# A change to a kernel

A Trainium2 kernel in raw Bass. Each change is traced through the code before it is run; then its result is given, and at the end why.

## The inputs

From the reference program:

~~~python
D_MODEL = 1024
BATCH = 1
SEQ = 512
DEPTH = 2
CHUNK = 64
Q_BLOCK = 128
A_HEADS = 8
A_HEAD_DIM = 64
A_WIDTH = A_HEADS * A_HEAD_DIM
IDX_HEADS = 8
IDX_DIM = 64
TOPK_MAX = 256
B_HEADS = 8
B_Q_LORA = 384
B_KV_LORA = 256
B_NOPE = 64
B_ROPE = 32
B_QK = B_NOPE + B_ROPE
B_V = 64
B_WIDTH = B_HEADS * B_V
ROPE_BASE = 10000.0
REL_BUCKETS = 32
REL_MAX_DIST = 128
D_FF = 2816
CONV_W = 3
EPS = 1e-6
IN_SIZES = (A_WIDTH, A_WIDTH, A_WIDTH,
            IDX_HEADS * IDX_DIM, IDX_DIM, IDX_HEADS,
            B_Q_LORA, B_KV_LORA, B_ROPE,
            D_MODEL, D_MODEL)
IN_COLS = 3 * A_WIDTH + IDX_HEADS * IDX_DIM + IDX_DIM + IDX_HEADS + B_Q_LORA + B_KV_LORA + B_ROPE + 2 * D_MODEL
DEPTH_2 = 1
HEAD_DIM = 64
DIL_PATTERNS = ((128, 1), (512, 4), (2048, 16))
DIL_BLOCK = 128
B_KV_HEADS = 2
B_GROUP = B_HEADS // B_KV_HEADS
CMP_LEN = 32
CMP_STRIDE = 16
CMP_HIDDEN = 128
SEL_BLOCK = 64
SEL_TOPN = 16
SEL_Q_CHUNK = 64
CMP_OVERLAP = (1.0, 2.0, 2.0, 2.0, 1.0)
WIN_LEN = 512
def setup_inputs(seed=0):
    out = dict(first_inputs(seed))
    for name, value in second_inputs(seed + 1).items():
        if name != "x":
            out[name + "_2"] = value
    return out
def setup_inputs(seed=0):
    import zlib
    import numpy as np
    out = dict(_drawn_inputs(seed))
    spreads = {}
    factors = {'rel_bias': 4.186,
     'norm_mix': 2.941,
     'a_q_norm': 8.0,
     'a_k_norm': 8.0,
     'b_cq_norm': 8.0,
     'b_ckv_norm': 8.0,
     'b_q_norm': 8.0,
     'b_k_norm': 8.0,
     'b_gate': 8.0,
     'conv_b': 4.359,
     'norm1_g_2': 8.0,
     'rel_bias_2': 5.532,
     'cmp_k_b1_2': 23.528,
     'cmp_v_b1_2': 64.0,
     'norm2_g_2': 4.819,
     'norm_f_g_2': 7.439}
    for name, (base, spread) in spreads.items():
        noise = np.random.default_rng([zlib.crc32(name.encode()), seed]).standard_normal(out[name].shape)
        drawn = base * np.exp(spread * noise) if base else spread * noise
        out[name] = jnp.asarray(drawn.astype(out[name].dtype))
    for name, factor in factors.items():
        out[name] = (out[name] * factor).astype(out[name].dtype)
    return out
~~~

## The kernel

This version passes the check below. Parts that the changes do not touch are left out, as marked.

~~~python
from contextlib import ExitStack
import numpy as np
import concourse.bass as bass
from concourse import mybir
F32 = mybir.dt.float32
F32R = mybir.dt.float32r
ALU = mybir.AluOpType
ACT = mybir.ActivationFunctionType
P = 128
S = 512
D = 1024
DC = D // P
LAYERS = 2
HEADS = 8
HD = 64
# ... lines 16 to 18 left out
QK, ROPE = 96, 32
FF = 2816
FC = FF // P
QB = S // P
# ... lines 23 to 29 left out
WT = 8
RING = 4
SPLIT = 2
HALVES = ((0, 12), (12, 10))
ARENA = 62
WIN = 2 * P * 2 + P
# ... lines 36 to 56 left out
C_ONE = 128
# ... lines 58 to 61 left out
C_EPS = C_VALID + 1
C_PERM = C_EPS + 1
C_COS = C_PERM + P
# ... lines 65 to 74 stand in the diff
INDEX = [(b, h) for b in range(1, QB) for h in range(HEADS)]
BESIDE_INDEX = [("cq", 0), ("cq", 1), ("cq", 2), ("ckv", 0), ("ckv", 1), ("qa", 0), ("qa", 1), ("qa", 2), ("qa", 3)]
INDEX_COUNT = (4, 4, 2, 2, 2, 2, 2, 3, 3)
# ... lines 78 to 83 left out
ROW_NORMS = ("lat", "b", "qk")
ROW_STAT = dict(lat=1, qk=0, b=1)
SPREADS_B = [(k, c) for c in range(4) for k in ("qn", "kn", "qr", "kr") if c < 2 or k[1] == "n"]
# ... lines 87 to 103 stand in the diff
        t += gates + projections if j else projections + gates
    t += [(("out", j), "v") for j in range(DC)]
    for part, (first, n) in enumerate(HALVES):
        t += [(("up", j), "v") for j in range(2 * first, 2 * (first + n))]
        t += [(("down", part, j), "v") for j in range(DC)]
# ... lines 109 to 118 stand in the diff
    t += [(("out", j), "v") for j in range(DC)]
    for part, (first, n) in enumerate(HALVES):
        for j in range(first, first + n):
# ... lines 122 to 136 left out
MIX, FFN = 0, 1
# ... lines 138 to 152 left out
class Section:
    def __init__(self, sem, name, passes, tiles, items):
        self.items = items
# ... lines 156 to 158 left out
        for n, (key, eng) in enumerate(tiles):
# ... lines 160 to 166 left out
        self.groups = len([0 for n in range(self.pairs) if closes(items[2 * n])])
        self.tile_done = sem(name + "tile_done")
        self.taken = {"v": sem(name + "tile_taken_v"), "a": sem(name + "tile_taken_a")}
# ... lines 170 to 177 left out
    def tile_no(self, key):
        return self.index[key]
    def wait_done(self, eng, L, key):
        eng.wait_ge(self.tile_done, L * self.tiles + self.index[key] + 1)
    def wait_taken(self, eng, L, key):
        who, c = self.release[self.index[key]]
        eng.wait_ge(self.taken[who], L * self.count[who] + c)
def cols(ap, first, n=1):
    return ap[:, first:first + n]
def two_blocks_kernel(nc, x_t, stream, par1, par2, consts, rows32, rows8, tables, spread, out_t, rows, scratch):
    with ExitStack() as ctx:
        def sb(name, shape, dt=F32):
            return ctx.enter_context(nc.sbuf_tensor(name, shape, dt))
        def sem(name):
            return ctx.enter_context(nc.semaphore(name))
        ring = sb("weight_ring", [P, RING, WT * P])
        w_hi = sb("w_hi", [P, SPLIT, WT * P], F32R)
        w_lo = sb("w_lo", [P, SPLIT, WT * P], F32R)
        x = sb("x", [P, DC, S])
        cst = sb("cst", [P, C_N])
# ... lines 198 to 205 left out
        work = sb("work", [P, 6, S])
# ... lines 207 to 212 left out
        psum = [ctx.enter_context(nc.psum_tensor(f"out_tile{i}", [P, S], F32)) for i in range(4)]
        turn = [ctx.enter_context(nc.psum_tensor(f"turned{i}", [P, S], F32)) for i in range(2)]
        stat = [ctx.enter_context(nc.psum_tensor(f"stat{i}", [P, S], F32)) for i in range(2)]
        def chunks(first, n):
            return arena[:, first:first + n, :]
        def parts(hi, lo, step=1):
            def at(k, cols=slice(0, S), rows=slice(0, P)):
# ... lines 220 to 222 left out
        qa, ka, va, vb = chunks(0, 4), chunks(4, 4), chunks(8, 4), chunks(12, 4)
        h_mix = parts(24, 54)
        qn, qr, kn, kr = chunks(16, 4), chunks(20, 2), chunks(32, 4), chunks(22, 2)
        turned1 = chunks(54, 2 * SLOTS)
        strips = chunks(24, 8)
        qi, ki = chunks(32, 4), chunks(36, 1)
        misc, kr_all = chunks(37, 1), chunks(38, 1)
        rows_hi = arena_r[:, 39, :]
        cq, ckv = parts(40, 43), parts(46, 48)
# ... lines 232 to 241 left out
        aq, ak, av, bq = chunks(0, 4), chunks(4, 4), chunks(8, 4), chunks(12, 4)
        kc, vc = parts(32, 34), parts(36, 38)
# ... lines 244 to 246 left out
        ksl, kw, v2 = chunks(47, 2), chunks(49, 2), chunks(51, 2)
# ... lines 248 to 256 left out
        ones = cols(cst, C_ONE, P)
# ... lines 258 to 260 left out
        wi = small[:, 0:32].rearrange("p (b h) -> p b h", h=HEADS)
        negmax, rsum, rinv = small[:, 32:40], small[:, 40:48], small[:, 48:56]
        top8 = small[:, 56:64]
        A = Section(sem, "one_", LAYERS, plan_first(), ITEMS_1)
        B = Section(sem, "two_", 1, plan_second(), ITEMS_2)
        norms = Norms(sem)
        landed = [sem(f"weights_landed{i}") for i in range(RING)]
# ... lines 268 to 280 left out
        strips_ready = sem("strips_ready")
        maskb_ready = sem("maskb_ready")
# ... lines 283 to 288 stand in the diff
        row_square = sem("row_square")
        row_used = sem("row_used")
# ... lines 291 to 303 left out
        weights_hi = sem("weights_hi")
        weights_split = sem("weights_split")
# ... lines 306 to 325 left out
        def plain(eng):
            eng.sem_inc(waited, 1)
        @block.sync
        def _(sp):
            total = LAYERS * W1_TILES + W2_TILES
            for i in range(XPARTS):
                part = slice(i * DC // XPARTS, (i + 1) * DC // XPARTS)
                sp.dma_start(x[:, part, :], x_t[:, part, :]).then_inc(load_x[i], 16)
                if i == 1:
                    sp.dma_start(cst[:, 0:C_COS], consts[:, 0:C_COS]).then_inc(load_first, 16)
# ... lines 336 to 350 left out
        def _(pe):
            state = {"block": 0, "begin": False}
            def matmul(out, lhs, rhs, start, stop, **kw):
                for n, (l, r) in enumerate(((lhs[1], rhs[0]), (lhs[0], rhs[1]), (lhs[0], rhs[0]))):
                    ins = pe.matmul(out, l, r, start=start and n == 0, stop=stop and n == 2, **kw)
                    if state["begin"]:
                        ins.then_inc(weights_begun, 1)
                        state["begin"] = False
                return ins
            def stage(sec, L, tiles, base):
                def weight(i=None, per=0, wide=1):
                    b = state["block"]
                    state["block"] += wide
                    n, at = b // WT, slice(b % WT * P, (b % WT + wide) * P)
# ... lines 365 to 377 left out
                def linear(key, rhs, nk, m=P, ready=None, signal=h_ready):
                    ps = bank(key)
                    for k in range(nk):
                        w = weight()
                        if ready is not None:
                            pe.wait_ge(signal, ready + (k + 1))
                        ins = matmul(ps[0:m, :], (w[0][:, 0:m], w[1][:, 0:m]), rhs(k), start=(k == 0), stop=(k == nk - 1))
                    ins.then_inc(sec.tile_done, 1)
                def linear_pair(keys, rhs, nk, ready=None, signal=h_ready, beside={}, used=False):
                    banks = [bank(key) for key in keys]
                    for k in range(nk):
                        if k in beside:
                            beside[k]()
                        for ps in banks:
                            w = weight()
                            if ready is not None and ps is banks[0]:
                                pe.wait_ge(signal, ready + (k + 1))
                            ins = matmul(ps[:, :], w, rhs(k), start=(k == 0), stop=(k == nk - 1))
                            if k == nk - 1:
                                ins.then_inc(sec.tile_done, 1)
                        if used and k < nk - 1:
                            ins.then_inc(h_used, 1)
                def token_major(name, lhs, nk, width=S, beside=None):
                    for k in range(nk):
                        if beside is not None and k in beside:
                            beside[k]()
                        w = weight(wide=4)
                        for b in range(QB):
                            ps = bank((name, b)) if k == 0 else psum[sec.tile_no((name, b)) % 4]
                            ins = matmul(ps[:, 0:width], lhs(k, slice(b * P, (b + 1) * P)), [part[:, 0:width] for part in w], start=(k == 0),
                                         stop=(k == nk - 1))
                            if k == nk - 1:
                                ins.then_inc(sec.tile_done, 1)
# ... lines 411 to 440 left out
                def spread_rows(key, norm):
# ... lines 442 to 449 left out
                    for rows, start in ((rows_hi, True), (rows_lo, False)):
                        g = slice(64 * c, 64 * c + 64) if kind in ("qr", "kr") else slice(32 * c, 32 * c + 4)
                        at = dict(ka=P, kn=P, qr=2 * P, kr=3 * P).get(kind, 0)
# ... lines 453 to 456 left out
                def attention(score, values, turned, keys, beside={}):
                    items, group = sec.items, 0
                    for i in range(sec.pairs + LAG_PV):
# ... lines 460 to 465 left out
                        if LAG_TURN <= i < sec.pairs + LAG_TURN:
                            for n in (2 * (i - LAG_TURN), 2 * (i - LAG_TURN) + 1):
# ... lines 468 to 470 left out
                                for k in range(keys(items[n])[0]):
                                    width = keys(items[n])[1]
# ... lines 473 to 475 left out
                        if i >= LAG_PV:
                            m = i - LAG_PV
                            pair = items[2 * m:2 * m + 2]
                            _, _, b = pair[0]
                            pe.wait_ge(sec.turn_taken, L * sec.turns + 2 * m + 2)
                            if opens(pair[0]) and group >= 2:
                                pe.wait_ge(sec.pv_taken, L * sec.groups + group - 1)
                            nk, width = keys(pair[0])
# ... lines 484 to 503 left out
            with pe.Fori(0, LAYERS) as L:
                state["block"] = 0
                weight, bank, lines, token_major, norm_sum, attention, linear_tiles, sums = stage(A, L, W1_TILES, 0)
                linear, linear_pair = lines
                latent_sums, head_sums, rope_sums, spread_rows = sums
                linear_pair((("qi", 0), ("qi", 1)), h_mix, DC, ready=L * 5 * DC, beside={2: lambda: norm_sum(L, MIX)},
# ... lines 510 to 517 stand in the diff
                for b in range(QB):
# ... lines 519 to 525 stand in the diff
                        latent_sums("cq", QLC, 0)
                    for q in index_batch(n):
                        b, h = INDEX[q]
                        r = slice(h % 2 * HD, h % 2 * HD + HD)
                        pe.matmul(bank(("idx", b, h))[:, 0:(b + 1) * P], qi[r, h // 2, b * P:(b + 1) * P],
                                  ki[r, 0, 0:(b + 1) * P], start=True, stop=True).then_inc(A.tile_done, 1)
# ... lines 532 to 535 left out
                    if key == ("qa", 3):
                        spread_rows("ckv", "lat")
                for key, lhs in ((("krr",), ident), (("krp",), perm)):
# ... lines 539 to 545 stand in the diff
                for r in range(2):
                    linear(("uqr", r), cq, QLC)
                head_sums("qa", 2, 0, True, False)
# ... lines 549 to 583 left out
                def pads_over():
                    A.wait_done(pe, L, ("vb", QB - 1))
                    for _ in range(W1_BLOCKS["pad"] // WT):
# ... lines 587 to 593 stand in the diff
                    plain(pe)
                def values_over():
                    A.wait_taken(pe, L, ("vb", QB - 1))
                    plain(pe)
                def score1(banks, pair):
                    kind, h, b = pair[0]
                    keys, queries = slice(0, (b + 1) * P), slice(b * P, (b + 1) * P)
                    if kind == "b":
# ... lines 602 to 605 left out
                        for e in range(2):
                            at = (h + e) % 4 * ROPE
# ... lines 608 to 619 left out
                    if (h, b) == (0, 1):
                        pe.wait_ge(selected, L * (QB - 1) + QB - 1)
# ... lines 622 to 639 left out
                for part, (first, n) in enumerate(HALVES):
                    n0 = A.tile_no(("up", 2 * first))
                    v0, at = A.release[n0][1], state["block"]
# ... lines 643 to 647 left out
                    with pe.Fori(1 - part, n // 2) as i:
                        for s in (0, 2):
                            pe.wait_ge(A.taken["v"], L * A.count["v"] + i * 4 + (v0 + s - 3))
# ... lines 651 to 660 left out
                pe.wait_ge(A.taken["a"], L * A.count["a"] + A.count["a"])
                pe.wait_ge(A.taken["v"], L * A.count["v"] + A.count["v"] - 2)
                pe.wait_ge(A.turn_taken, L * A.turns + A.turns)
            state["block"] = 0
            weight, bank, lines, token_major, norm_sum, attention, linear_tiles, _ = stage(B, 0, 0, LAYERS * W1_TILES)
# ... lines 666 to 679 stand in the diff
                    matmul(ps[:, 0:64].rearrange("p (g n) -> p g n", n=32), w, both(src, at), start=(k == 0), stop=False,
                           skip_group_check=True)
# ... lines 682 to 687 stand in the diff
            matmul(ps[:, 0:64], w2k, gelu(0, slice(0, 64)), start=True, stop=True).then_inc(B.tile_done, 1)
            ps = bank(("vcmp",))
            pe.wait_ge(gelu_done, 2)
            for g in range(2):
                ins = matmul(ps[:, g * HD:(g + 1) * HD], gelu(1, slice(g * 32, g * 32 + P)), [w[:, 0:HD] for w in w2v],
# ... lines 693 to 702 stand in the diff
            token_major("av", h_mix, DC)
            for c in range(4):
                linear(("bq", c), h_mix, DC)
            B.wait_taken(pe, 0, ("bq", 3))
            B.wait_taken(pe, 0, ("vcmp",))
# ... lines 708 to 735 left out
            for part, (first, n) in enumerate(HALVES):
                n0 = B.tile_no(("gate", first))
                v0, a0, at = B.release[n0 + 1][1] - 1, B.release[n0][1] - 1, state["block"]
                pe.wait_ge(B.taken["v"], v0)
# ... lines 740 to 744 left out
                with pe.Fori(1 - part, n // 2) as i:
                    for s in (0, 2):
                        pe.wait_ge(B.taken["a"], i * 2 + (a0 + s // 2 - 1))
                        pe.wait_ge(B.taken["v"], i * 2 + (v0 + s // 2 - 1))
# ... lines 749 to 759 left out
        def _(act):
# ... lines 761 to 769 left out
            def load_strips(dst, t, signal):
                act.wait_ge(rows_out, 16 * (t + 1))
                row = P * (WIN - 1)
                src = bass.AP(tensor=scratch.tensor, offset=t * HEADS * row + P - 1,
# ... lines 774 to 807 left out
            def norm_upper(base, dst, used=None, last=None):
                for k in range(DC):
# ... lines 810 to 815 left out
                    act.activation(dst(k)[0], turn[k % 2][:, :], ACT.Copy).then_inc(normed_hi, 1)
            def p1col(L, c):
                return p1[:, bass.ds(L * PC_N + c, 1)]
            def take(sec, L, key, dst, rows=P):
                act.activation(dst, psum[sec.tile_no(key) % 4][0:rows, :], ACT.Copy).then_inc(sec.taken["a"], 1)
            def attention(sec, L, turned, width):
                items = sec.items
                for n in range(len(items) + 2 * LAG_TURN):
                    if n < len(items):
                        sec.wait_taken(act, L, ("score",) + items[n])
# ... lines 826 to 829 left out
                    if n >= 2 * LAG_TURN:
# ... lines 831 to 834 left out
                        act.wait_ge(sec.turn_done, L * len(items) + m + 1)
# ... lines 836 to 850 left out
            with act.Fori(0, LAYERS) as L:
                def take_tile(key, dst, rows=P):
                    A.wait_done(act, L, key)
                    take(A, L, key, dst, rows)
                def square_and_take(key, dst):
                    A.wait_done(act, L, key)
                    row_square_of(L, key, psum[A.tile_no(key) % 4][:, :])
                    take(A, L, key, dst)
                root(L, MIX)
# ... lines 860 to 867 stand in the diff
                        count = L * (QLC + KVLC) + m * QLC + k + 1
                        act.wait_ge(latent_raw, count)
                        act.activation(dst(k)[0], latent_bank(name, k), ACT.Copy).then_inc(latent_hi, 1)
# ... lines 871 to 884 left out
                for r in range(2):
                    A.wait_done(act, L, ("uqr", r))
                    act.activation(qr[:, r, :], psum[A.tile_no(("uqr", r)) % 4][:, :], ACT.Copy).then_inc(rope_raw, 1)
# ... lines 888 to 901 left out
                for b in range(QB):
                    take_tile(("va", b), va[:, b, :])
# ... lines 904 to 913 stand in the diff
                norm_upper(L * 3 * DC + DC, h_ffn)
                for j in range(DC):
                    for g, name in ((1, "gb"), (0, "ga")):
# ... lines 917 to 920 left out
                        act.activation(work[:, 2 * (j % 2) + g, :], psum[A.tile_no((name, j)) % 4][:, :], ACT.Sigmoid,
                                       bias=p1[:, bass.ds(c, 1)]).then_inc(A.taken["a"], 1)
# ... lines 923 to 930 left out
                for part, (first, n) in enumerate(HALVES):
                    n0 = A.tile_no(("up", 2 * first))
                    v0 = A.release[n0][1]
                    with act.Fori(0, n // 2) as i:
                        for s in range(4):
# ... lines 936 to 940 left out
                            if s >= 2:
                                g = 2 * (s - 2) + 1
                                act.wait_ge(A.taken["v"], L * A.count["v"] + i * 4 + (v0 + g))
                                act.activation(work[:, s + 2, :], work[:, g, :], ACT.Silu).then_inc(silu_done, 1)
# ... lines 945 to 950 left out
            norm_upper(LAYERS * 3 * DC, h_mix, LAYERS * 2 * (DC - 1), lambda: B.wait_done(act, 0, ("aq", 1)))
# ... lines 952 to 957 left out
            B.wait_done(act, 0, ("kcmp",))
            act.activation(k_cmp[:, 0, 0:64], psum[B.tile_no(("kcmp",)) % 4][:, 0:64], ACT.Copy)\
               .then_inc(B.taken["a"], 1)
            B.wait_done(act, 0, ("vcmp",))
            act.activation(v_cmp[0:NCMP, 0, 0:P], psum[B.tile_no(("vcmp",)) % 4][0:NCMP, 0:P], ACT.Copy)\
# ... lines 963 to 992 left out
        def _(dve):
            def took(ins, sec):
                ins.then_inc(sec.taken["v"], 1)
            def tile(sec, L, key):
                sec.wait_done(dve, L, key)
                return psum[sec.tile_no(key) % 4]
# ... lines 999 to 1057 left out
                    took(dve.tensor_tensor(qi[:, c, :], tile(A, L, ("qi", c))[:, :], scale, ALU.mult), A)
# ... lines 1059 to 1078 left out
            def attention(sec, L, bias, width, gate, target, beside):
                items, group = sec.items, 0
                for i in range(sec.pairs + LAG_PV):
# ... lines 1082 to 1091 left out
                    if 1 <= i <= sec.pairs:
# ... lines 1093 to 1098 left out
                        if kind == "cmp" and b == 0:
                            dve.drain()
                            ins = dve.tensor_tensor(rinv[:, c:c + 2], rinv[:, c:c + 2],
# ... lines 1102 to 1109 left out
                    if i >= LAG_PV and closes(items[2 * (i - LAG_PV)]):
                        m = i - LAG_PV
                        kind, h, _ = items[2 * m]
                        dve.wait_ge(sec.pv_done, L * sec.pairs + m + 1)
                        split(stat[group % 2][:, :], target(kind, h // 2)).then_inc(sec.pv_taken, 1)
# ... lines 1115 to 1138 left out
            for twice in range(2):
                dve.tensor_tensor(pos[:, 1, :, twice], p2[:, P2_POS:P2_POS + 16], pos[:, 0, :, twice].bitcast(F32),
                                  ALU.subtract)
            with dve.Fori(0, LAYERS) as L:
# ... lines 1143 to 1148 stand in the diff
                def add_index(n):
                    for q in index_batch(n):
                        b, h = INDEX[q]
# ... lines 1152 to 1180 left out
                def latent_input(name, n, column, dst):
                    m, factor = ("cq", "ckv").index(name), spread_wait(L, name)
                    for k in range(n + 1):
                        if k < n:
# ... lines 1185 to 1187 left out
                            ins = dve.scalar_tensor_tensor(out=latent_bank(name, k), in0=chunk, scalar=p1col(L, column + k),
# ... lines 1189 to 1193 left out
                        if k >= 1:
                            hi, lo = dst(k - 1)
                            dve.wait_ge(latent_hi, L * (QLC + KVLC) + m * QLC + k)
                            ins = dve.tensor_tensor(lo, latent_bank(name, k - 1), hi.bitcast(F32), ALU.subtract)
# ... lines 1198 to 1227 left out
                def apply_two(keys, count):
                    for name, c in keys:
                        dst = buffers[name][:, c, :]
# ... lines 1231 to 1252 left out
                for j in range(DC):
# ... lines 1254 to 1262 left out
                    split(work[:, 4, :], merged(j)).then_inc(merged_done, 1)
# ... lines 1264 to 1297 left out
                    ps = tile(B, 0, ("aq", c))[:, :]
                    took(dve.scalar_tensor_tensor(out=aq[:, c, :], in0=ps, scalar=-HD ** -0.5, in1=scale, op0=ALU.mult,
                                                  op1=ALU.mult), B)
            scale = inverse_root(LAYERS, MIX)
            norm_input(LAYERS * 3 * DC, lambda k: cols(p1, LAYERS * PC_N + k), scale, h_mix, scale_queries)
# ... lines 1303 to 1323 stand in the diff
                cb = work[:, e, 200:201]
                dve.tensor_tensor(cb, ps[:, 64:65], cols(p2, b1), ALU.add)
# ... lines 1326 to 1334 left out
                dve.tensor_scalar(th, th, 1.0, 0.5, ALU.add, ALU.mult)
                dve.drain()
# ... lines 1337 to 1345 stand in the diff
                took(dve.tensor_copy(gates[:, b, :], ps[:, 256:280]), B)
            for c in range(2, 4):
                took(dve.tensor_scalar(aq[:, c, :], tile(B, 0, ("aq", c))[:, :], -HD ** -0.5, None, ALU.mult), B)
            for c in range(4):
                took(dve.tensor_copy(ak[:, c, :], tile(B, 0, ("ak", c))[:, :]), B)
            for b in range(QB):
                took(dve.tensor_copy(av[:, b, :], tile(B, 0, ("av", b))[:, :]), B)
            for c in range(4):
                took(dve.tensor_scalar(bq[:, c, :], tile(B, 0, ("bq", c))[:, :], -HD ** -0.5, None, ALU.mult), B)
# ... lines 1355 to 1359 left out
            def gate2(item):
# ... lines 1361 to 1363 left out
                at = 3 * h + ("cmp", "sel", "win").index(kind)
# ... lines 1365 to 1377 left out
            for part, (first, n) in enumerate(HALVES):
                n0 = B.tile_no(("gate", first))
                a0 = B.release[n0][1] - 1
                with dve.Fori(0, n // 2) as i:
                    for s in (1, 3):
                        dve.wait_ge(B.tile_done, i * 4 + (n0 + s + 1))
                        dve.wait_ge(B.taken["a"], i * 2 + (a0 + s // 2 + 1))
# ... lines 1385 to 1390 left out
            last = inverse_root(LAYERS + 1, MIX)
            for k in range(DC):
                dve.scalar_tensor_tensor(out=arena[:, k, :], in0=x[:, k, :], scalar=cols(p2, P2_NF + k),
                                         in1=last, op0=ALU.mult, op1=ALU.mult)\
# ... lines 1395 to 1414 stand in the diff
            def normalise(sec, L, n, gate):
                kind, h, b = sec.items[n]
                pool.wait_ge(sec.inverse_ready, L * sec.pairs + n // 2 + 1)
                plain(pool)
# ... lines 1419 to 1425 stand in the diff
            pool.wait_ge(load_first, 16)
            with pool.Fori(0, LAYERS) as L:
# ... lines 1428 to 1434 left out
                pool.wait_ge(maskb_ready, L * 2 + 1)
                plain(pool)
                pool.memset(maskb[0:64, S - 64:S], BIG).then_inc(maskb_ready, 1)
                for n in range(early, before):
                    split_tile(*place(n))
                for n in range(before, go_on):
                    pool.wait_ge(landed[n % RING], place(n)[2])
                    pool.sem_inc(weights_hi, 1)
                    pool.sem_inc(weights_split, 1)
                for n in range(0, A.turns, 2):
# ... lines 1445 to 1448 left out
                    if n == A.turns // 4 + 2:
                        pool.wait_ge(strips_in, L * 16 + 16)
                        plain(pool)
                        pool.memset(strips[0:64, :, S - 64:S], BIG).then_inc(strips_ready, 1)
                    normalise(A, L, n, None)
# ... lines 1454 to 1465 stand in the diff
                    normalise(B, 0, n, None)
                    continue
# ... lines 1468 to 1470 left out
                at = 3 * h + ("cmp", "sel", "win").index(kind)
# ... lines 1472 to 1493 left out
    for half in range(2):
# ... lines 1495 to 1532 left out
def _blocks(w, order="col", width=P):
    k = w.shape[0] // P
    n = -(-w.shape[1] // width)
    out = np.zeros((n, k, P, P), w.dtype)
    for j in range(n):
        part = w[:, j * width:(j + 1) * width]
        out[j, :, :, :part.shape[1]] = part.reshape(k, P, part.shape[1])
    if order == "row":
        out = out.transpose(1, 0, 2, 3)
    return out.reshape(n * k, P, P)
def _paired(blocks, k):
    first = blocks[:2 * k].reshape(2, k, P, P).transpose(1, 0, 2, 3).reshape(-1, P, P)
    return np.concatenate([first, blocks[2 * k:]])
# ... lines 1546 to 1554 left out
    for at, n in HALVES:
# ... lines 1556 to 1559 left out
def _twice(w):
    return np.concatenate([w, w], axis=1)
def _columns(v):
    return v.reshape(-1, P).T
def _stream(a):
    parts = []
    for l in range(LAYERS):
        z = a["w_in"][l]
# ... lines 1568 to 1575 stand in the diff
        parts += [_blocks(ukv[:, :, 0].reshape(KVL, -1)), np.zeros((W1_BLOCKS["fill"], P, P), z.dtype)]
        parts += [_blocks(ka), _blocks(va, "row"), _blocks(ukv[:, :, 1].reshape(KVL, -1), "row")]
        parts += [np.zeros((W1_BLOCKS["pad"], P, P), z.dtype)]
        parts += [_merge(_blocks(a["w_proj_a"][l]), _blocks(a["w_proj_b"][l]), _blocks(ga), _blocks(gb))]
        up = a["w_up"][l]
        parts += [_paired(_blocks(a["w_out"][l]), DC)] + _ffn(up[:, :FF], up[:, FF:], a["w_down"][l])
# ... lines 1582 to 1593 stand in the diff
    b = np.concatenate(parts)
    assert b.shape[0] == WT * (LAYERS * W1_TILES + W2_TILES)
    return np.ascontiguousarray(b.reshape(-1, WT, P, P).transpose(0, 2, 1, 3)).reshape(-1, P, WT * P)
def _parameters(a):
    p = np.zeros((P, LAYERS, PC_N), np.float32)
    for l in range(LAYERS):
# ... lines 1600 to 1605 left out
        for gain, plain, turned in ((a["b_q_norm"][l], PC_BQ, PC_BQR), (a["b_k_norm"][l], PC_BK, PC_BKR)):
            q[:, plain], q[:, turned] = np.tile(gain[:HD], 2), np.tile(gain[HD:], 4)
# ... lines 1608 to 1617 left out
def kernel(**inputs):
# ... lines 1619 to 1638 left out
    scratch = nc.dram_tensor("bias_rows", (3, HEADS, P * (WIN - 1)), F32, kind="Internal").ap()
    rows = nc.dram_tensor("bias_kept", (3 * HEADS, WIN), F32, kind="Internal").ap()
# ... lines 1641 to 1644 left out
~~~

## The check

Each version is built for the chip and then run in the instruction-level simulator with its race detector on. The run must end, and the outputs must be finite and agree with the reference within bounds. A version can fail by a data race, a semaphore race, a deadlock, NaN or inf, wrong values, a read of memory that it has not written, or a refusal by the build. The simulator fills memory that was never written with NaN and refuses most reads of bytes that still belong to an earlier tile.

## Change 1, to the kernel above

~~~diff
--- before.py
+++ after.py
@@ -65,10 +65,10 @@
 C_SIN = C_COS + S
 C_CMP = C_SIN + S
 C_N = C_CMP + QB * 32
-W1_BLOCKS = dict(qi=32, misc=8, ki=8, cq=24, ckv=16, qa=32, uqr=6, uqn=12, kn=8, fill=6, ka=32, va=32, vb=8, pad=16, merge=192,
+W1_BLOCKS = dict(qi=32, misc=8, cq=24, ckv=16, qa=32, uqr=6, uqn=12, kn=8, fill=6, ka=32, va=32, vb=8, pad=24, merge=192,
                  out=64, up=352, down=176)
 W1_TILES = sum(W1_BLOCKS.values()) // WT
-W2_BLOCKS = dict(aq0=16, kc=16, vc=16, w1=32, w2=2, padw=6, ksl=16, kw=16, v2=32, aq=16, ak=32, av=32, bq=32, out=64,
+W2_BLOCKS = dict(aq0=16, kc=8, vc=8, ksl=8, kw=8, w1=32, v2=32, w2=2, padw=6, aq=16, ak=32, av=32, bq=32, out=64,
                  up=352, down=176, pad=8)
 W2_TILES = sum(W2_BLOCKS.values()) // WT
 assert W1_TILES % RING == 0 and W2_TILES % RING == 0
@@ -87,17 +87,19 @@
 SPREADS_A = [(k, c) for c in range(4) for k in ("qa", "ka")]
 SPREADS = ["cq", "ckv"] + SPREADS_B + SPREADS_A
 SPREAD_AT = {k: n for n, k in enumerate(SPREADS)}
+NONE = 3
+V2 = 2 * P + 24
 def index_batch(n):
     return range(sum(INDEX_COUNT[:n]), sum(INDEX_COUNT[:n + 1]))
 def plan_first():
-    t = [(("qi", c), "v" if c < 2 else "a") for c in range(4)] + [(("misc",), "a"), (("ki",), "a"), (("wi",), "v")]
+    t = [(("qi", c), "v" if c < 2 else "a") for c in range(4)] + [(("misc",), "a"), (("wi",), "v")]
     for n, key in enumerate(BESIDE_INDEX):
         t += [(key, "a")] + [(("idx",) + INDEX[q], "v") for q in index_batch(n)]
     t += [(("krr",), "v"), (("krp",), "v")] + [(("uqr", r), "v") for r in range(2)]
     t += [(("qn", 0), "a")] + [(("qp", r), "v") for r in range(2)] + [(("qn", c), "a") for c in range(1, 4)]
     t += [(("kn", c), "a") for c in range(4)] + [(("ka", c), "a") for c in range(4)]
     t += [(("va", b), "a") for b in range(QB)] + [(("vb", b), "a") for b in range(QB)]
-    t += [(("none", n), "a") for n in range(2)]
+    t += [(("none", n), "a") for n in range(NONE)]
     t += attention_tiles(ITEMS_1)
     for j in range(DC):
         projections, gates = [(("pb", j), "v"), (("pa", j), "v")], [(("gb", j), "a"), (("ga", j), "a")]
@@ -109,10 +111,8 @@
     return t
 def plan_second():
     t = [(("aq", c), "v") for c in range(2)]
-    t += [(("kc", g), "v") for g in range(2)] + [(("vc", g), "v") for g in range(2)]
-    t += [(("hk",), "v"), (("hv",), "v"), (("kcmp",), "a"), (("vcmp",), "a")]
-    t += [(("ksl", g), "v") for g in range(2)] + [(("kw", g), "v") for g in range(2)]
-    t += [(("v2", b), "v") for b in range(QB)]
+    t += [((name,), "v") for name in ("kc", "vc", "ksl", "kw", "hk", "hv")]
+    t += [(("v2", b), "v") for b in range(QB)] + [(("kcmp",), "a"), (("vcmp",), "a")]
     t += [(("aq", c), "v") for c in range(2, 4)] + [(("ak", c), "v") for c in range(4)]
     t += [(("av", b), "v") for b in range(QB)] + [(("bq", c), "v") for c in range(4)]
     t += attention_tiles(ITEMS_2)
@@ -283,6 +283,8 @@
         latent_raw = sem("latent_raw")
         latent_hi = sem("latent_hi")
         index_relu = sem("index_relu")
+        index_keys = sem("index_keys")
+        blocks_ready = sem("blocks_ready")
         selected = sem("selected")
         rope_raw = sem("rope_raw")
         rope_ready = sem("rope_ready")
@@ -510,8 +512,7 @@
                             used=True)
                 pe.wait_ge(rows_ready, len(bias_parts))
                 linear_pair((("qi", 2), ("qi", 3)), h_mix, DC, ready=L * 5 * DC + DC)
-                linear(("misc",), h_mix, DC, m=96)
-                linear(("ki",), h_mix, DC)
+                linear(("misc",), h_mix, DC)
                 ps = bank(("wi",))
                 A.wait_taken(pe, L, ("misc",))
                 plain(pe)
@@ -519,7 +520,7 @@
                     ins = pe.transpose(ps[:, b * 32:(b + 1) * 32], misc[0:32, 0, b * P:(b + 1) * P], ident[0:32, 0:32])
                 ins.then_inc(A.tile_done, 1)
                 A.wait_taken(pe, L, ("qi", 1))
-                A.wait_taken(pe, L, ("ki",))
+                pe.wait_ge(index_keys, L + 1)
                 for n, key in enumerate(BESIDE_INDEX):
                     linear(key, h_mix, DC)
                     if key == ("ckv", 0):
@@ -539,7 +540,7 @@
                     ps = bank(key)
                     plain(pe)
                     for i in range(4):
-                        ins = pe.matmul(ps[32 * i:32 * i + 32, :], lhs[64:96, 64:96], misc[64:96, 0, :], start=True,
+                        ins = pe.matmul(ps[32 * i:32 * i + 32, :], lhs[32:64, 32:64], misc[32:64, 0, :], start=True,
                                         stop=True)
                     ins.then_inc(A.tile_done, 1)
                 pe.wait_ge(latent_ready, L * 2 + 1)
@@ -587,7 +588,7 @@
                         weight(wide=WT)
                         state["begin"] = False
                         pe.nop().then_inc(weights_begun, 1)
-                    for _ in range(2):
+                    for _ in range(NONE):
                         pe.nop().then_inc(A.tile_done, 1)
                 def spreads_over():
                     pe.wait_ge(spread_taken, L * len(SPREADS) + len(SPREADS))
@@ -666,14 +667,14 @@
             linear, linear_pair = lines
             linear_pair((("aq", 0), ("aq", 1)), h_mix, DC, ready=LAYERS * 5 * DC,
                         beside={2: lambda: norm_sum(LAYERS, MIX)}, used=True)
-            linear_pair((("kc", 0), ("kc", 1)), h_mix, DC, ready=LAYERS * 5 * DC + DC)
-            for g in range(2):
-                linear(("vc", g), h_mix, DC)
+            linear_pair((("kc",), ("vc",)), h_mix, DC, ready=LAYERS * 5 * DC + DC)
+            for name in ("ksl", "kw"):
+                linear((name,), h_mix, DC)
             def both(src, at):
                 return [arena_r[:, first:first + 2, at:at + 32] for first in src]
-            for key, src, last in ((("hk",), (32, 34), ("kc", 1)), (("hv",), (36, 38), ("vc", 1))):
+            for n, (key, src) in enumerate(((("hk",), (32, 34)), (("hv",), (36, 38)))):
                 ps = bank(key)
-                B.wait_taken(pe, 0, last)
+                pe.wait_ge(blocks_ready, n + 1)
                 for k in range(16):
                     w = weight()
                     at = 2 * k % 16 * 32 + 2 * k // 16
@@ -682,6 +683,7 @@
                     ins = matmul(ps[:, 64:66], w, (pos[:, 0, k, :], pos[:, 1, k, :]), start=False, stop=(k == 15),
                                  skip_group_check=True)
                 ins.then_inc(B.tile_done, 1)
+            token_major("v2", h_mix, DC, V2)
             w2k, w2v = weight(), weight()
             ps = bank(("kcmp",))
             pe.wait_ge(gelu_done, 1)
@@ -693,10 +695,6 @@
                              start=True, stop=True)
             ins.then_inc(B.tile_done, 1)
             weight(wide=W2_BLOCKS["padw"])
-            for name in ("ksl", "kw"):
-                for g in range(2):
-                    linear((name, g), h_mix, DC)
-            token_major("v2", h_mix, DC, 2 * P + 24)
             for name, first in (("aq", 2), ("ak", 0)):
                 for c in range(first, 4):
                     linear((name, c), h_mix, DC)
@@ -860,8 +858,10 @@
                 norm_upper(L * 3 * DC, h_mix, L * 2 * (DC - 1), lambda: A.wait_done(act, L, ("qi", 1)))
                 for c in range(2, 4):
                     take_tile(("qi", c), qi[:, c, :])
-                take_tile(("misc",), misc[0:96, 0, :], 96)
-                take_tile(("ki",), ki[:, 0, :])
+                A.wait_done(act, L, ("misc",))
+                both = psum[A.tile_no(("misc",)) % 4]
+                act.activation(misc[0:HD, 0, :], both[0:HD, :], ACT.Copy)
+                act.activation(ki[HD:P, 0, :], both[HD:P, :], ACT.Copy).then_inc(A.taken["a"], 1)
                 def latent_upper(name, n, dst):
                     m = ("cq", "ckv").index(name)
                     for k in range(n):
@@ -904,10 +904,10 @@
                 load_strips(strips, 0, strips_in)
                 for b in range(QB):
                     take_tile(("vb", b), vb[:, b, :])
-                A.wait_done(act, L, ("none", 1))
+                A.wait_done(act, L, ("none", NONE - 1))
                 A.wait_taken(act, L, ("vb", QB - 1))
                 plain(act)
-                for _ in range(2):
+                for _ in range(NONE):
                     act.sem_inc(A.taken["a"], 1)
                 attention(A, L, turned1, lambda item: (item[2] + 1) * P)
                 load_table(ACT.Sigmoid)
@@ -1143,6 +1143,9 @@
                 scale = inverse_root(L, MIX)
                 norm_input(L * 3 * DC, lambda k: p1col(L, PC_MIX + k), scale, h_mix,
                            lambda kept: scale_index_queries(L, kept), mix_rstd[:, 0, :])
+                A.wait_taken(dve, L, ("misc",))
+                plain(dve)
+                dve.tensor_copy(ki[0:HD, 0, :], ki[HD:P, 0, :]).then_inc(index_keys, 1)
                 weights = tile(A, L, ("wi",))[:, 0:QB * 32].rearrange("p (b h) -> p b h", h=32)[:, :, 0:HEADS]
                 took(dve.tensor_scalar(wi, weights, HEADS ** -0.5 * HD ** -0.5, None, ALU.mult), A)
                 dve.drain()
@@ -1303,21 +1306,35 @@
             for e in range(2):
                 for part in gelu(e):
                     dve.memset(part.bitcast(F32), 0.0)
-            for name, buf in (("kc", kc), ("vc", vc)):
+            lower, upper = slice(0, HD), slice(HD, P)
+            def both_halves(name, dst):
+                ps = tile(B, 0, (name,))
+                for g, half in enumerate((lower, upper)):
+                    for to in (lower, upper):
+                        ins = dve.tensor_copy(dst(g)[to], ps[half, :])
+                took(ins, B)
+            def split_blocks(buf, src):
                 for g in range(2):
-                    ps = tile(B, 0, (name, g))
                     places = []
                     for part in buf(g):
                         part = part.rearrange("p (r n) -> p r n", n=32)
                         places.append([part[0:HD], part[HD:P, 0:15, :], part[HD:P, 15:16, 0:31]])
-                    src = ps[:, :].rearrange("p (n r) -> p r n", r=16)
-                    sources = [src[0:HD], src[HD:P, 1:16, :], src[HD:P, 0:1, 1:32]]
+                    tokens = src(g).rearrange("p (n r) -> p r n", r=16)
+                    sources = [tokens[0:HD], tokens[HD:P, 1:16, :], tokens[HD:P, 0:1, 1:32]]
                     for p, q in zip(places[0], sources):
                         dve.tensor_copy(p, q)
                     dve.drain()
-                    for n, (p, h, q) in enumerate(zip(places[1], places[0], sources)):
+                    for p, h, q in zip(places[1], places[0], sources):
                         ins = dve.tensor_tensor(p, q, h.bitcast(F32), ALU.subtract)
-                    took(ins, B)
+                ins.then_inc(blocks_ready, 1)
+            both_halves("kc", lambda g: work[:, g, :])
+            both_halves("vc", lambda g: work[:, 2 + g, :])
+            dve.drain()
+            split_blocks(kc, lambda g: work[:, g, :])
+            both_halves("ksl", lambda g: ksl[:, g, :])
+            both_halves("kw", lambda g: kw[:, g, :])
+            split_blocks(vc, lambda g: work[:, 2 + g, :])
+            dve.drain()
             for e, (key, b1) in enumerate(((("hk",), P2_B1K), (("hv",), P2_B1V))):
                 ps = tile(B, 0, key)
                 u, t, th = (work[:, e, c:c + 64] for c in (0, 64, 128))
@@ -1337,9 +1354,6 @@
                 dve.tensor_tensor(t, th, u, ALU.mult)
                 dve.drain()
                 split(t, gelu(e, slice(0, 64))).then_inc(gelu_done, 1)
-            for name, buf in (("ksl", ksl), ("kw", kw)):
-                for g in range(2):
-                    took(dve.tensor_copy(buf[:, g, :], tile(B, 0, (name, g))[:, :]), B)
             for b in range(QB):
                 ps = tile(B, 0, ("v2", b))
                 dve.tensor_copy(v2[:, b // 2, b % 2 * 256:b % 2 * 256 + 256], ps[:, 0:256])
@@ -1395,20 +1409,27 @@
                    .then_inc(out_ready, 1)
         @block.gpsimd
         def _(pool):
-            def split_upper(number, s, arrived, begun=None):
+            whole, values, two = (WT, P), (WT // 4, V2), (2, P)
+            def blocks_of(tile, used):
+                n, width = used
+                space = WT * P // n if used == values else P
+                return tile.rearrange("p (w c) -> p w c", c=space)[:, 0:n, 0:width]
+            def split_upper(number, s, arrived, begun=None, used=whole):
                 pool.wait_ge(landed[s], arrived)
                 pool.wait_ge(weights_begun, (number if begun is None else begun) + 1)
                 plain(pool)
-                pool.tensor_tensor(w_hi[:, s % SPLIT, :].rearrange("p (w c) -> p w c", c=P),
-                                   ring[:, s, :].rearrange("p (w c) -> p w c", c=P),
-                                   ones.unsqueeze(1).to_broadcast([P, WT, P]), ALU.mult).then_inc(weights_hi, 1)
-            def split_lower(number, s):
+                n, width = used
+                pool.tensor_tensor(blocks_of(w_hi[:, s % SPLIT, :], used), blocks_of(ring[:, s, :], used),
+                                   cols(cst, C_ONE).unsqueeze(1).to_broadcast([P, n, width]), ALU.mult)\
+                    .then_inc(weights_hi, 1)
+            def split_lower(number, s, used=whole):
                 pool.wait_ge(weights_hi, number + 1)
-                pool.tensor_tensor(w_lo[:, s % SPLIT, :], ring[:, s, :], w_hi[:, s % SPLIT, :].bitcast(F32),
-                                   ALU.subtract).then_inc(weights_split, 1)
-            def split_tile(number, s, arrived):
-                split_upper(number, s, arrived)
-                split_lower(number, s)
+                pool.tensor_tensor(blocks_of(w_lo[:, s % SPLIT, :], used), blocks_of(ring[:, s, :], used),
+                                   blocks_of(w_hi[:, s % SPLIT, :].bitcast(F32), used), ALU.subtract)\
+                    .then_inc(weights_split, 1)
+            def split_tile(number, s, arrived, used=whole):
+                split_upper(number, s, arrived, used=used)
+                split_lower(number, s, used)
             def group(number, turn):
                 for s in range(RING):
                     split_tile(number + s, s, turn * 16 + 16)
@@ -1419,7 +1440,7 @@
                 part = prob(n, NCMP if kind == "cmp" else (b + 1) * P)
                 pool.tensor_scalar(part, part, rinv[:, n % 8:n % 8 + 1], 1.0 if gate is None else gate, ALU.mult,
                                    ALU.mult).then_inc(sec.prob_even, 1)
-            before = -(-sum(W1_BLOCKS[k] for k in ("qi", "misc", "ki", "cq", "ckv", "qa", "ka", "va", "uqr", "uqn", "kn", "fill", "vb")) // WT)
+            before = -(-sum(W1_BLOCKS[k] for k in ("qi", "misc", "cq", "ckv", "qa", "ka", "va", "uqr", "uqn", "kn", "fill", "vb")) // WT)
             pads = W1_BLOCKS["pad"] // WT
             early, go_on = before // RING * RING, before + pads
             assert go_on % RING == RING - SPLIT
@@ -1454,12 +1475,15 @@
                 with pool.Fori((go_on + SPLIT) // RING, W1_TILES // RING) as i:
                     group(L * W1_TILES + i * RING, L * (W1_TILES // RING) + i)
             first, last = LAYERS * W1_TILES, LAYERS * W1_TILES + W2_TILES - W2_BLOCKS["pad"] // WT
-            ready = first + sum(W2_BLOCKS[k] for k in ("aq0", "kc", "vc", "w1", "w2", "padw", "ksl", "kw", "v2", "aq", "ak", "av",
+            ready = first + sum(W2_BLOCKS[k] for k in ("aq0", "kc", "vc", "ksl", "kw", "w1", "v2", "w2", "padw", "aq", "ak", "av",
                                                        "bq")) // WT + 1
-            with pool.Fori(first // RING, ready // RING) as i:
-                group(i * RING, i)
-            for n in range(ready // RING * RING, ready):
-                split_tile(n, n % RING, 16 * (n // RING + 1))
+            at, used = 0, {}
+            for k, blocks in W2_BLOCKS.items():
+                for n in range(at // WT, (at + blocks) // WT if k != "w2" else at // WT + 1):
+                    used[first + n] = values if k == "v2" else two if k == "w2" else whole
+                at += blocks
+            for n in range(first, ready):
+                split_tile(n, n % RING, 16 * (n // RING + 1), used[n])
             for n in range(0, B.turns, 2):
                 kind, h, b = B.items[n]
                 if kind == "A":
@@ -1568,8 +1592,8 @@
         sizes = (512, 512, 512, 512, 64, 8, QL, KVL, ROPE, D, D)
         qa, ka, va, qi, ki, wi, cq, ckv, kr, ga, gb = np.split(z, np.cumsum(sizes)[:-1], axis=1)
         mixed = np.zeros((D, P), z.dtype)
-        mixed[:, 0:8], mixed[:, 64:96] = wi, kr
-        parts += [_paired(_blocks(qi[:, :2 * P]), DC), _paired(_blocks(qi[:, 2 * P:]), DC), _blocks(mixed), _blocks(_twice(ki)), _blocks(cq), _blocks(ckv), _blocks(qa)]
+        mixed[:, 0:8], mixed[:, 32:64], mixed[:, 64:128] = wi, kr, ki
+        parts += [_paired(_blocks(qi[:, :2 * P]), DC), _paired(_blocks(qi[:, 2 * P:]), DC), _blocks(mixed), _blocks(cq), _blocks(ckv), _blocks(qa)]
         uq = a["b_w_uq"][l].reshape(QL, HEADS, QK)
         parts += [_blocks(uq[:, :, HD:].reshape(QL, -1)), _blocks(uq[:, :, :HD].reshape(QL, -1))]
         ukv = a["b_w_ukv"][l].reshape(KVL, HEADS, 2, HD)
@@ -1582,12 +1606,11 @@
     z = a["w_in_2"][0]
     sizes = (512, 512, 512, 512, 128, 128, 128, 128, 128, 128, 24)
     aq, ak, av, bq, kc, vc, ksl, vsl, kw, vw, gl = np.split(z, np.cumsum(sizes)[:-1], axis=1)
-    def groups(w):
-        return np.concatenate([_blocks(_twice(w[:, g * HD:(g + 1) * HD])) for g in range(2)])
     w2k, w2v = a["cmp_k_w2_2"][0], a["cmp_v_w2_2"][0]
-    parts += [_paired(_blocks(aq[:, :2 * P]), DC), _paired(groups(kc), DC), groups(vc), a["cmp_k_w1_2"][0].reshape(16, P, P), a["cmp_v_w1_2"][0].reshape(16, P, P)]
+    parts += [_paired(_blocks(aq[:, :2 * P]), DC), _paired(_blocks(np.concatenate([kc, vc], axis=1)), DC)]
+    parts += [_blocks(ksl), _blocks(kw), a["cmp_k_w1_2"][0].reshape(16, P, P), a["cmp_v_w1_2"][0].reshape(16, P, P)]
+    parts += [_blocks(np.concatenate([vsl, vw, gl, np.zeros((D, P), z.dtype)], axis=1), "row")]
     parts += [_twice(w2k)[None], _twice(w2v)[None], np.zeros((W2_BLOCKS["padw"], P, P), z.dtype)]
-    parts += [groups(ksl), groups(kw), _blocks(np.concatenate([vsl, vw, gl, np.zeros((D, P), z.dtype)], axis=1), "row")]
     parts += [_blocks(aq[:, 2 * P:]), _blocks(ak), _blocks(av, "row"), _blocks(bq), _paired(_blocks(np.roll(a["w_out_2"][0], -D // 2, axis=0)), DC)]
     parts += _ffn(a["w_gate_2"][0], a["w_up_2"][0], a["w_down_2"][0])
     parts += [np.zeros((W2_BLOCKS["pad"], P, P), z.dtype)]
~~~

### Trace

1. Hunks in order.
   - Block tables: `ki` dropped, `pad` 16 to 24; W2 reordered, with `kc`, `vc`, `ksl`, `kw` at 8 blocks each.
   - Plans: the `ki` tile goes, `none` becomes 3; the second plan has one tile per name, with `v2` before `kcmp`.
   - Semaphores `index_keys` and `blocks_ready` are added.
   - PE: `misc` at m=128, a wait on `index_keys`, `krr`/`krp` on rows 32:64, three nops, second-section order, `token_major` moved.
   - ACT: `misc` split into `misc[0:64]` and `ki[64:128]`; three increments.
   - DVE: copy of `ki` upper to lower; `both_halves` and `split_blocks` through `work`.
   - Pool: partial splits with `used`.
   - Host: stream packing.

2. Tile totals. In W1, `ki` loses 8 blocks and `pad` gains 8, so W1_TILES is unchanged. Old W2 head: 16+16+16+32+2+6+16+16+32 = 152. New: 16+8+8+8+8+32+32+2+6 = 120. The drop is 32 blocks, 4 tiles, so the remainder by RING is unchanged and both asserts hold. `before` falls by one and `pads` rises by one, so `go_on` is unchanged. `before` sums 32+8+24+16+32+32+32+6+12+8+6+8 = 216, giving 27 tiles; `go_on` = 27+3 = 30, and 30 % 4 = 2 = RING−SPLIT. `early` = 24, so tiles 24..26 are split and 27..29 only signalled. The old figures were 28 and 2 pads. The pads loop on PE is `range(W1_BLOCKS["pad"] // WT)`, three trips, each with a `weights_begun` increment.

3. Bank phase. Tiles go to `psum[n % 4]`. Removing `ki` and adding one `none` leaves every tile from the attention on at its old number, and shifts those before by one. `tile_no` is used on both sides, so this closes for A. `latent_bank` has its definition left out; it cannot be judged here.
   For B: old head count is 2+4+4+4+4 = 18; new is 2+6+4+2 = 14. The difference of four keeps later tiles on the same bank.

4. Is alignment of weight positions kept in W2? Blocks: aq0 0..15, kc/vc 16..31, ksl 32..39, kw 40..47, w1 48..79, v2 80..111, w2 112..113, padw 114..119. PE consumes the same order: pair(kc,vc) 16, `ksl` 8, `kw` 8, hk 16, hv 16, v2 8×wide 4 = 32, w2k, w2v, padw 6. `weight(wide=4)` begins at 80, a multiple of 8, so each wide read sits in one tile. Host order is aq, pair, ksl, kw, w1k, w1v, row-order v2, w2k, w2v, padw. It agrees.

5. Does the partial split leave unread or stale columns? `used` runs `at // WT` to `(at+blocks)//WT`: v2 gives tiles 10..13 as `values`; w2 gives tile 14 only; padw at 114 gives range(14, 15), since 114//8 = 14 and 120//8 = 15, and its loop comes after w2. So tile 14 is first set to `two`, then overwritten to `whole` by padw. That is only a wider split: harmless. The range for w2 is (14, 15). All keys: aq at 120 gives 15 onward. `ready` sums through bq: 120+16+32+32+32 = 232, 29 tiles, plus 1 = 30, so keys to 29 exist, as `out` follows with 64 blocks.
   Values: (2, 280). `space` = 1024//2 = 512; the view is two groups of 512 columns, 0:280 of each. Reads in `token_major` are `part[:, 0:width]` with width V2 = 280 of a slice 512 wide. Covered. The `ones` broadcast is the obstacle here: `cols(cst, C_ONE).unsqueeze(1)` on a [P,1] view gives [P,1,1], broadcast to [P,2,280]; for whole [P,8,128]. Column C_ONE holds one as the old 128-wide `ones` started there. Legal as a step-zero read.

6. Unrolled loop: previously `group(i*RING, i)` in a Fori from `first // RING`, with `arrived` = turn*16+16. Now n//RING gives 16*(n//RING+1). Same values, and same `ready` tail handling.

7. ACT `misc` and `ki`. `act.activation(misc[0:HD, 0, :], both[0:HD, :])` carries no increment; the second does, on `A.taken["a"]`. Readers of `misc` (PE transpose of rows 0:32, `krr` rows 32:64) wait on the taken count.
   Does completion of the second imply that the first has landed? ScalarE's queue is strict FIFO by the Trainium skill on engine queues, and an engine-attached update fires on completion. The code relies on the same shape on DVE: in the unchanged `v2` lines `dve.tensor_copy(v2...)` has no increment and the following `took(...)` carries it. So this closes.

8. `misc` columns. Host: wi in 0:8, kr in 32:64, ki in 64:128. PE transpose reads rows 0:32. `krr` uses `lhs[32:64, 32:64]` with rows 32:64. `ident` blocks are diagonal. For `perm`, old slice was [64:96,64:96]; the rope permutation repeats per 32 rows since it also serves tiled rope heads, as `qp` uses. Plausible, though the builder of `C_PERM` is left out. Operand start partition 32 with 32 rows is a legal row tile.

9. Does the row-tile change collide on PSUM? Four outputs at 32*i use column tiles in different quadrants, all with row tile 32; same row tile, so no cross-row collision within the loop.

10. `ki` copy on DVE: `A.wait_taken(dve, L, ("misc",))`, `plain(dve)`, then copies ki[64:128] to ki[0:64] and increments `index_keys`. PE waits `L + 1`, before all index matmuls. Does this DVE copy overwrite ki while the previous layer reads it? At layer 1, index matmuls of layer 0 finished long before; the DVE has consumed all `idx` tiles of layer 0 itself. ACT's write of ki[64:128] in layer 1 follows `misc` done, which follows all PE work of layer 0. What of arena reuse? ki is chunk 36 and `vc` of section two is 36..39; DVE writes both in order, with ACT's `ki`/`misc` writes earlier. Closed.
    Does PE still see ACT's ki[64:128]? DVE waited on ACT's count before incrementing, so the order is transitive. Removed wait `wait_taken(("ki",))` is replaced. The `wi` tile wait on ("misc",) stays.
    Deadlock: DVE reaches this after `norm_input`, which includes `scale_index_queries` for qi 0,1; `misc` needs h_mix and ACT only. ACT takes qi 2, 3 first. No cycle.

11. `both_halves`: src `ps[half, :]` is PSUM, dst `work[lower/upper, g, :]` is SBUF. One tensor input; partition shift of 64 is between quadrants 0 and 2. Work chunks 0..3: who else uses `work` then? ACT wrote it in layer 1's FFN and DVE reads it there; the PE does not. `inverse_root`/`norm_input` buffers may lie in `work`, but on DVE the drain and order protect. `gelu` uses work[:, e, 0:201] for e in 0, 1: kc halves are chunks 0, 1, read by `split_blocks(kc)`, which ends before; vc is in 2, 3; an added `dve.drain()` precedes the gelu writes. Chunk 0/1 closes.

12. `split_blocks`: `places` tensors at [HD:P] with r 0:15 from tokens r 1:16. The old `sources` came from PSUM; now SBUF `work`. In the subtraction `tensor_tensor(p, q, h)`: both inputs SBUF, quadrants equal (0/0 or 2/2). The tokens rearrangement "(n r) -> r n" matches the former. The upper half's last place [HD:P, 15:16, 0:31] leaves element 31 unwritten, as before.
    The signal: `ins.then_inc(blocks_ready, 1)` is after the `for g` loop by indentation, so n+1 per buffer; PE waits n+1. Within it, hi copies of g=0 are drained before subtraction.

13. Deadlock on banks in B. Tile order: aq0 0, aq1 1, kc 2, vc 3, ksl 4, kw 5, hk 6, hv 7, v2 8..11, kcmp 12, vcmp 13. DVE releases: aq 0, 1, kc, vc, ksl, kw, hk, hv, v2. hk on bank 2 needs kc taken, done. hv on bank 3 needs vc. v2 b=0 on bank 0 needs ksl, b=1 kw, b=2 hk, b=3 hv. hv is released after DVE's gelu work on hk, and needs PE's hv tile. All v2 banks open at k = 0. PE then computes kcmp after v2, bank 0, released by DVE's v2 b=0. DVE does gelu before v2, ACT takes kcmp, vcmp. No cycle. Each `taken` count follows plan order on "v": kc, vc, ksl, kw, hk, hv, v2 matches DVE order.

14. `ksl` and `kw` at chunks 47..50: previously written after gelu; now before it. Do they overlap live data? `gelu` buffers' addresses are left out; `h_mix = parts(24, 54)` with its default step 1 for eight chunks gives hi 24..31 and lo 54..61. No overlap with 47..52. `kc` 32..35, `vc` 36..39. `pos` is left out.

15. The idle pads: `none` waits: ACT waits for `("none", 2)` and increments three times; release counts for later "a" tiles count three. Net "a" count: minus `ki`, plus one; the same. PE `nop` increments are three. Consistent.

16. `V2` in `token_major("v2", h_mix, DC, V2)`: bank reads in DVE `ps[:, 256:280]`. Two 512-wide blocks per tile agree with row order of four P-blocks. Unsplit columns 280:512 are never read. Tile 14 is whole.

17. Weighing. Every count and address traced agrees. The riskiest access is PE's read of `ki[0:64]` for the index scores; `pe.wait_ge(index_keys, L + 1)` behind DVE's `A.wait_taken(dve, L, ("misc",))` closes it. Residual doubt is in left-out lines: `C_PERM` contents, `latent_bank`, `pos` and `gelu` chunks. The forecast is a pass.

Verdict before the run: it passes the check (chance of passing: 69 in 100).

### Result

The version failed with a semaphore race.

~~~text
SemaphoreRace: SP (I-15077) waits for semaphore $173 weights_split >= 27, which can be met by Pool (I-14363) (incremented it to 27) and also by Pool (I-14366) (incremented it to 28): on hardware the wait may pass after either.
~~~

## Trying a fix

`SP` needs `weights_split` at 27, the split of tile 26; Pool's increment to 28 can pass it. Without `ki`, `before` is 216 / 8 = 27 and `early` 24, so tiles 24 to 26 are split directly before the loop over `range(before, go_on)`; before the change both were 28 and that first loop was empty. For tile 27 Pool waits only on `landed`, then runs `pool.sem_inc(weights_split, 1)`, a plain increment which does not wait for the still running `split_lower` of tile 26. It is ordered after neither `SP`'s wait nor increment 27. A repair can make Pool observe its own splits before the plain increments. One wait before the loop covers tiles 27 to 29 in both layers. ACT's `none` increments already have such a wait on `vb`, and PE's nops wait on `vb` being done.

~~~diff
--- before.py
+++ after.py
@@ -1459,4 +1459,6 @@
                 for n in range(early, before):
                     split_tile(*place(n))
+                pool.wait_ge(weights_split, L * W1_TILES + before)
+                plain(pool)
                 for n in range(before, go_on):
                     pool.wait_ge(landed[n % RING], place(n)[2])
~~~

The wait for `L * W1_TILES + before` is 27 in layer 0, so increment 28 follows the completed split of tile 26, and `SP` cannot be released early. Pool has issued every split it waits for, and those splits depend only on loads and earlier weight tiles, so no cycle arises; no count or space changes. The remaining risk is a second fault that this race hid, likely around `latent_bank`, `work` or the reordered second section, whose left-out lines cannot be checked. Chance of passing: 70 in 100.

The patched version passed the check.

The run confirms that ordering Pool's plain increments behind its own splits ends the race, and no second fault showed; the patched version was not run on a chip. It cures the fault. It gives up only the freedom to signal the pad tiles while tile 26's split runs, and keeps the whole change. The try's words "no count or space changes" pass over one count: `plain(pool)` raises `waited` once more in each layer, and no printed line waits for it.

## Why change 1 failed

An increment that a `>=` wait did not count is safe if ordered after the wait or after the increments counted. By the Trainium skill's page on PSUM, the sequencer handles semaphore operations itself and waits only until earlier engine instructions are dispatched. Program order is thus not enough. Previously no split stood directly before these increments.

A chip can be harmed (not run): SP's wait, likely guarding slot 2's refill, could pass while Pool reads `ring[:, s, :]`.

The trace in hindsight. Step 2 fell short, though its figures are right. It computed "tiles 24..26 are split and 27..29 only signalled" and stopped at matching totals and `go_on % RING`. It gave the old 28 for `before` but never worked out the old `early`, which shows `range(early, before)` coming to life. It did not ask whether the two loops' increments of one semaphore land in program order.

The printed `split_lower` ends in a compute instruction's `.then_inc(weights_split, 1)`, with no wait on that semaphore before the plain increments. That was enough to ask the question. ACT's lines for the `none` tiles showed the needed form: a wait on its own `taken` count before `sem_inc`.

In the passing kernel the `maskb_ready` wait, `plain(pool)` and the memset came between the last split and the plain increments. That this wait ordered the last split is likely, not shown.

Step 15 checked only the counts of the extra pad tile for PE and ACT, and did not return to Pool's side. Step 17 then named the `ki` read as the riskiest access, while the patched version passes with that access untouched. Step 3 is too wide, without harm: the `qi` tiles and `misc` stand ahead of `ki` in the plan and keep their numbers. The shift begins at `wi` and ends before the attention tiles. Step 10 is too narrow, also without harm, in saying that `misc` needs `h_mix` and ACT only: as tile 4 it uses the bank of `("qi", 0)`, which DVE releases. By the order that step 10 gives, DVE does so before its copy of `ki`, so no cycle follows.

To carry over. When a change to block counts moves loop bounds such as `early` and `before`, list which loops become non-empty. Wherever a plain `sem_inc` now follows a compute instruction that increments the same semaphore, look for a wait between them that orders the `sem_inc` after that instruction's completion, or for an order that puts the `sem_inc` after every wait that counts that instruction. For `>=` waits either is enough. The same holds for an increment on a `nop`.
